# A change to a kernel

A Trainium2 kernel in raw Bass. Each change is traced through the code before it is run; then its result is given, and at the end why.

## The inputs

From the reference program:

~~~python
D_MODEL = 1024
BATCH = 1
SEQ = 256
DEPTH = 2
DN_ALPHA = (2.0 * DEPTH) ** 0.25
DN_BETA = (8.0 * DEPTH) ** -0.25
LN_EPS = 1e-5
NEG_INF = -1e30
D_FF = 256 * ((8 * D_MODEL // 3 + 255) // 256)
MACARON_WEIGHT = 0.5
CONV_CH = D_MODEL
CONV_WIDTH = 31
SSM_D_INNER = D_MODEL
SSM_HEAD_DIM = 64
SSM_HEADS = SSM_D_INNER // SSM_HEAD_DIM
SSM_GROUPS = 4
SSM_HEADS_PER_GROUP = SSM_HEADS // SSM_GROUPS
SSM_STATE = 128
SSM_CONV_WIDTH = 4
SSM_CHUNK = 256
SSM_CONV_DIM = SSM_D_INNER + 2 * SSM_GROUPS * SSM_STATE
NSA_HEAD_DIM = 64
NSA_HEADS = D_MODEL // NSA_HEAD_DIM
NSA_KV_HEADS = 4
NSA_GQA = NSA_HEADS // NSA_KV_HEADS
CMP_LEN = 32
CMP_STRIDE = 16
CMP_HIDDEN = 2 * NSA_HEAD_DIM
SEL_BLOCK = 64
N_SELECT = 16
WINDOW = 512
Q_BLOCK = 64
FORCED_SCORE = 1e4
ROPE_THETA = 10000.0
N_BRANCH = 3
A_IN = 2 * CONV_CH
B_IN = 2 * SSM_D_INNER + 2 * SSM_GROUPS * SSM_STATE + SSM_HEADS
C_IN = NSA_HEADS * NSA_HEAD_DIM + 6 * NSA_KV_HEADS * NSA_HEAD_DIM + 3 * NSA_HEADS
def setup_inputs(seed=0):
    out = dict(first_inputs(seed))
    for name, value in second_inputs(seed + 1).items():
        if name != "x":
            out[name + "_2"] = value
    return out
def setup_inputs(seed=0):
    import zlib
    import numpy as np
    out = dict(_drawn_inputs(seed))
    spreads = {}
    factors = {'ada_b': 8.0,
     'conv_a_b': 8.0,
     'norm_a_g': 8.0,
     'norm_a_b': 8.0,
     'ssm_conv_b': 8.0,
     'ssm_a_log': 2.668,
     'ssm_d': 6.433,
     'ssm_norm_w': 8.0,
     'cmp_pe_k': 8.0,
     'cmp_pe_v': 8.0,
     'cmp_k_w1': 8.0,
     'cmp_k_w2': 8.0,
     'cmp_v_w1': 4.925,
     'cmp_v_w2': 4.173,
     'norm_mix_2': 3.054,
     'att_q_norm_2': 8.0,
     'att_k_norm_2': 8.0,
     'att_sinks_2': 61.792,
     'm_head_norm_2': 7.019}
    for name, (base, spread) in spreads.items():
        noise = np.random.default_rng([zlib.crc32(name.encode()), seed]).standard_normal(out[name].shape)
        drawn = base * np.exp(spread * noise) if base else spread * noise
        out[name] = __import__('jax').numpy.asarray(drawn.astype(out[name].dtype))
    for name, factor in factors.items():
        out[name] = (out[name] * factor).astype(out[name].dtype)
    return out
~~~

## The kernel

This version passes the check below. Parts that the changes do not touch are left out, as marked.

~~~python
from contextlib import ExitStack
import numpy as np
import concourse.bass as bass
from concourse import mybir
F32 = mybir.dt.float32
F32R = mybir.dt.float32r
BF16 = mybir.dt.bfloat16
ALU = mybir.AluOpType
ACT = mybir.ActivationFunctionType
AX = mybir.AxisListType.X
P = 128
S = 256
D = 1024
ND = D // P
DEPTH = 2
RING = 9
HIGH = 3
FF = 2816
NF = FF // P
FF2 = 4096
NF2 = FF2 // P
TAPS_A, TAPS_B = 31, 4
NXB = 16
# ... lines 24 to 44 left out
C_ATT = C_SSM + 12
C_PC = C_ATT + 16
C_WO = C_PC + 8
C_FFN1 = C_WO + 8
N1 = C_FFN1 + 3 * NF
# ... lines 50 to 61 left out
N2 = E_FFN + 2 * NF2
def mix1(i):
    if i < C_CK:
        return i - C_MIX
    if i < C_PA:
# ... lines 67 to 72 stand in the diff
def gate_b(n):
    return C_SSM + 3 * (n // 2) + 2 * (n % 2)
def gate_c(n):
    return C_ATT + (n if n < 3 else 2 * n - 2)
# ... lines 77 to 83 stand in the diff
    for name, n in parts:
        out[name] = at
        at += n
    out["all"] = at
    return out
PAR1 = offsets([("ada_b", 72), ("ada_next", 16), ("ln_g", 24), ("ln_b", 24), ("aw", ND * TAPS_A), ("ab", 8), ("ag", 8), ("abb", 8),
                ("xw", NXB * TAPS_B), ("xb", NXB), ("nw", 8), ("dsk", 8), ("dtb", 1), ("alog", 1),
# ... lines 91 to 119 left out
    for par in range(2):
# ... lines 121 to 154 left out
class Modulation:
    def __init__(self, sem):
        self.landed = [sem(f"ada_landed{k}") for k in range(ND)]
# ... lines 158 to 163 left out
class Stream:
    def __init__(self, per_layer, landed, done, base=0):
        self.n, self.landed, self.done, self.base = per_layer, landed, done, base
    def first(self, l):
        return self.base + l * self.n
    def slot(self, l, i):
        return (self.first(l) + i) % RING
    def landed_value(self, l, i, rounds=0):
        return 16 * ((self.first(l) + i) // RING + 1 + rounds)
# ... lines 173 to 179 stand in the diff
    dtt=1, dttc=1, acs=1, acsc=1, xt=4, xdt=4, cb=4, cbm=4, bc=16, ee=16, arg=16, mm=16, yh=16, ysil=8, bnorm=8,
    cs=2, csr=2, cmx=2, cex=2, cp=2, ct=2, ptc=2, sc=16, nmx=16, ex=16, pr=16, tr=16, ptt=16, oc=4, vtt=2)
SIGNALS2 = dict(
    usq=16, uvar=2, usd=2, copied=11, hsq=4, hvar=9, hsd=9, qn=5, rotp=5, rope=5, dup=1,
    dupc=1, fexp=1, mt=1, rt=1, mtc=1, qk=4, qkm=4, bc=4, me=4, arg=4, ee=4, mm=4, num=4, absd=4, hh=4, hm=4,
    sc=4, nmx=4, ex=4, pr=4, tr=4, ptt=4, pv=4, oc=2, gcopy=8, outsg=1, outm=8, relu=NF2, hid=NF2, hidhi=NF2, hidlo=NF2, xres=8,
    umod=16, uhi=16, ulo=16, hi=2 * NF2 + MIX2, lo=NF2, lo_g=NF2 + MIX2, vtt=1, vtc=1)
SHARED = ("umod", "uhi", "ulo", "copied", "arg", "ee", "mm", "sc", "ex", "pr", "vtt")
# ... lines 188 to 191 left out
def memory(nc, ctx):
    def sb(name, n, dt=F32):
        return ctx.enter_context(nc.sbuf_tensor(name, [P, n], dt))
    def typed_twice(name, n):
        with nc.sbuf_tensor(name, [P, n], F32) as whole:
            pass
        return whole, sb(name + "_parts", n, F32R)
    m = Buffers()
    def tiles(a, n):
        return a.rearrange("p (n t) -> p n t", n=n)
    m.ring, m.low = typed_twice("ring", RING * 1024)
    m.high = sb("high", HIGH * 1024, F32R)
    h, hparts = typed_twice("h", ND * S)
    m.h, m.uhi = tiles(h[:], ND), tiles(hparts[:], ND)
    u, ulo = typed_twice("u", ND * S)
    m.u, m.ulo = tiles(u[:], ND), tiles(ulo[:], ND)
    eb = sb("eb", 2048)
    cmp_, cmp_parts = typed_twice("cmp", 2048)
    m.par2 = sb("par2", DEPTH * PAR2["all"])
    m.rs_h = sb("rs_h", S)
    m.entry = sb("entry", 96)
    m.ln_last = sb("ln_last", 16)
# ... lines 214 to 223 stand in the diff
    vt = sb("vt", 1024)
    gr = sb("gr", 512)
    vb = sb("vb", 1024)
    small = sb("small", 512)
    sg = sb("sg", 1024)
    st = sb("st", 512)
    m.con = sb("con", CON["all"])
    m.con_of = lambda name, n=P, at=0: m.con[:, CON[name] + at:CON[name] + at + n]
    m.conb = sb("conb", max(CON1["all"], CON2["all"]))
    m.par = sb("par", PAR1["all"])
    m.cvec = sb("cvec", 16)
    m.mod = sb("mod", 72)
    m.sc1 = sb("sc1", 24)
    m.raw = sb("raw", 24)
    m.raw_moved = sb("raw_moved", 16)
    m.zero = sb("zero", 512, BF16)
    m.eb, m.pt = eb, pt
    m.ada = [buf[:, k * 1024:(k + 1) * 1024] for buf, n in ((xc, 4), (z, 2), (qr, 2)) for k in range(n)]
# ... lines 242 to 245 left out
    m.uhi_ffn = tiles(acr[:], ND)
    m.sq = tiles(eb[:], ND)
    m.silu = tiles(pt[:, 0:768], 3)
    m.hid, m.hidlo = tiles(pt[:, 768:1536], 3), tiles(ptr[:, 768:1536], 3)
# ... lines 250 to 255 stand in the diff
    m.xdt = xp[:, 0:2048].rearrange("p (a f) -> p a f", a=2)
    m.yb = tiles(xp[:, 2048:4096], ND)
    m.xc = tiles(xc[:], NXB)
    m.pcmp = cmp_[:, 0:1024].rearrange("p (a h n) -> p a h n", a=2, h=16)
    m.ptc = cmp_[:, 1024:2048].rearrange("p (g t) -> p g t", g=4)
    m.z = tiles(z[:], ND)
    m.qr = tiles(qr[:], ND)
# ... lines 263 to 286 left out
    m.gate_a = tiles(pt[:, 2048:4096], ND)
    m.sq_a = m.gate_a
    m.gate_b_raw = [(kraw, sg)[n // 4][:, (n % 4) * S:(n % 4 + 1) * S] for n in range(8)]
    m.gate_b_halves = [tiles(kraw[:], 4), tiles(sg[:], 4)]
    m.gate_b = tiles(xc[:, 2048:4096], ND)
    m.gate_c = m.z
    m.gate2 = tiles(xp[:, 0:4096], 16)
# ... lines 294 to 299 left out
    m.mm = pt[:, 768:1536].rearrange("p (b t) -> p b t", b=2)
# ... lines 301 to 324 left out
    m.ps = ctx.enter_context(nc.psum_tensor("ps", [P, 8, 512], F32))
    return m
def chunk_of(m, i):
    at = ((m.first + i) % RING) * 1024
    return m.ring[:, at:at + 1024]
def chunk_tile(m, i, k, a=0, b=P):
    return chunk_of(m, i)[:, k * P + a:k * P + b]
def high_of(m, i):
    at = ((m.first + i) % HIGH) * 1024
    return m.high[:, at:at + 1024]
def low_of(m, i):
    at = ((m.first + i) % RING) * 1024
    return m.low[:, at:at + 1024]
def product3(mm, out, m, i, k, xh, xl, start, stop, cols=(0, P), **kw):
    a, b = k * P + cols[0], k * P + cols[1]
    hi, lo = high_of(m, i)[:, a:b], low_of(m, i)[:, a:b]
    mm(out, hi, xh, start=start, stop=False, **kw)
    mm(out, hi, xl, start=False, stop=False, **kw)
    return mm(out, lo, xh, start=False, stop=stop, **kw)
def two(ps, bank, a=0, n=256):
    return ps[:, bank, a:a + 2 * n].rearrange("p (n t) -> p n t", n=2)
def stream_weights(sp, m, source, stream):
    def load(c, it=0):
        src = source[bass.ds(c + it * RING, 1)].rearrange("a p n -> (a p) n")
        slot = stream.slot(0, c)
        sp.wait_ge(stream.done, stream.done_value(0, c - RING, it))
        sp.dma_start(m.ring[:, slot * 1024:(slot + 1) * 1024], src).then_inc(stream.landed[slot], 16)
# ... lines 352 to 360 left out
        last = mm(m.ps[:, 7, j:j + 1], m.ada_acc[:, j * P:(j + 1) * P], m.con_of("ones", 1), start=True, stop=True)
    last.then_inc(ada.columns, 1)
def modulation_rows(t, mm, m, ada, g):
    for k in range(ND):
        t.wait_ge(ada.landed[k], 16 * (g + 1))
# ... lines 366 to 371 left out
        last = nc.tensor.transpose(m.ps[:, 3, a * P:(a + 1) * P], m.ada_rows[:, a * P:(a + 1) * P], m.con_of("ident"))
    return last
def tensor1(nc, t, m, sem, stream, ada):
    ps, con = m.ps, m.con_of
    landed, done = stream.landed, stream.done
    mm = nc.tensor.matmul
    def layer(l):
        m.first = stream.first(l)
        at = lambda name, k: l * SIGNALS1[name] + k
        landed_at = lambda i, rounds=0: stream.landed_value(l, i, rounds)
        done_at = lambda i, rounds=0: stream.done_value(l, i, rounds)
        c1 = lambda name, n=P, at=0: m.conb[:, CON1[name] + at:CON1[name] + at + n]
        def low_made(i):
            if i < C_PA:
                t.wait_ge(sem["lo_g"], at("lo_g", NF + mix1(i) + 1))
            else:
                t.wait_ge(sem["lo_m"], at("lo_m", mix1(i) - FRONT + 1))
        def project(i, out):
            low_made(i)
            for k in range(ND):
                last = product3(mm, out, m, i, k, m.uhi[:, k], m.ulo[:, k], start=k == 0, stop=k == ND - 1)
# ... lines 393 to 403 left out
        def ffn(q, cb):
# ... lines 405 to 408 left out
            def up(i, f, fk):
                for c in range(2):
                    t.wait_ge(sem["lo"], at("lo", 2 * NF * q + 2 * fk + c + 1))
                    for k in range(ND):
                        last = product3(mm, ps[:, 4 + f % 3, c * S:(c + 1) * S], m, i + c, k, m.uhi_ffn[:, k], m.ulo[:, k],
                                        start=k == 0, stop=k == ND - 1)
                    last.then_inc(done, 1)
# ... lines 416 to 422 stand in the diff
                        if k == ND - 1:
                            last.then_inc(done, 1)
            def down(i, f, fk, last=False):
                t.wait_ge(sem["lo_g"], at("lo_g", q * (NF + FRONT) + fk + 1))
                t.wait_ge(sem["hidlo"], at("hidlo", q * NF + fk + 1))
                for n in range(ND):
                    x = product3(mm, ps[:, n // 2, (n % 2) * S:(n % 2 + 1) * S], m, i, n, m.hidhi[:, f % 3],
# ... lines 430 to 440 left out
            for f in range(19, NF):
# ... lines 442 to 447 left out
        unit = lambda j: 4 + j % 4
        j = 0
        for n in range(8):
            if n >= 4:
                t.wait_ge(sem["glu"], at("glu", n - 3))
            elif n == 3:
                t.wait_ge(sem["sg"], at("sg", 1))
            if n == 0:
                low_made(C_GLU + 1)
                for k in range(ND):
                    t.wait_ge(sem["ulo"], at("ulo", 8 + k + 1))
                    for c in range(2):
                        last = product3(mm, ps[:, unit(3 * c), c * S:(c + 1) * S], m, C_GLU + c, k, m.uhi[:, k], m.ulo[:, k],
# ... lines 461 to 510 left out
        def project_gate_a(n):
            if n == 0:
                t.wait_ge(sem["xconv"], at("xconv", NXB))
# ... lines 514 to 521 left out
        def out_product(i, out, src):
            t.wait_ge(landed[stream.slot(l, i)], landed_at(i))
            for k in range(ND):
                last = mm(out, chunk_tile(m, i, k), src[:, k], start=k == 0, stop=k == 7)
            last.then_inc(done, 1)
# ... lines 527 to 548 left out
        for b in range(2):
            t.wait_ge(sem["kpe"], at("kpe", b + 1))
            for c in range(2):
                i = C_CK + 2 * b + c
                t.wait_ge(landed[stream.slot(l, i)], landed_at(i))
# ... lines 554 to 614 left out
            t.wait_ge(sem["mm"], at("mm", h + 1))
# ... lines 616 to 620 left out
        for a in range(2):
            t.wait_ge(sem["xdt"], at("xdt", 2 * a + 2))
            for h in range(16):
                lo = 64 * (h % 2)
# ... lines 625 to 629 left out
        t.wait_ge(sem["outm"], at("outm", 3))
# ... lines 631 to 646 left out
        for h in range(16):
# ... lines 648 to 652 left out
            if h < 15:
                if r == 0:
                    if g == 0:
                        t.wait_ge(sem["csr"], at("csr", 2))
                    else:
                        t.wait_ge(sem["outm"], at("outm", 4 + g))
# ... lines 659 to 699 left out
        def scores(i):
# ... lines 701 to 704 left out
            for r in range(4):
                h = 4 * g + r
                lo = 64 * (h % 2)
                last = mm(score_view(ps, i, a)[:, place_of(r)], m.qr[lo:lo + 64, h // 2, a * P:(a + 1) * P],
                          m.kr[lo:lo + 64, b, g, 0:kl], start=True, stop=True)
# ... lines 710 to 720 left out
        def values(i2):
            g, a = i2 // 2, i2 % 2
            o = ps[:, 0, :].rearrange("p (i t) -> p i t", i=2)
            if a == 0:
                if g >= 1:
                    t.wait_ge(sem["oc"], at("oc", g))
# ... lines 727 to 737 left out
        def three_groups(n):
            i = C_PC + n
            t.wait_ge(landed[stream.slot(l, i)], landed_at(i))
            for k in range(6):
                mm(ps[:, 4 + n, 0:S], chunk_tile(m, i, k), m.oT[:, k], start=k == 0, stop=False)
        def last_group(n):
            i = C_PC + n
# ... lines 745 to 750 stand in the diff
        t.wait_ge(sem["outm"], at("outm", 8))
        t.wait_ge(sem["gcopy"], at("gcopy", 16))
        scores(0)
        scores(1)
# ... lines 755 to 759 left out
        for i in range(16):
# ... lines 761 to 767 left out
            elif i % 2 == 0 and i <= 10:
                t.wait_ge(sem["outm"], at("outm", 8 + i // 2))
                gate_product(2 + i // 2, 1)
            elif i % 2 == 1:
                if i <= 11:
                    t.wait_ge(sem["gcopy"], at("gcopy", 19 + i // 2))
                else:
                    t.wait_ge(sem["outm"], at("outm", 8 + i // 2))
                if i == 1:
                    t.wait_ge(sem["bnorm"], at("bnorm", 8))
                out_product(out_b(i // 2), ps[:, 1, 0:S], m.yb)
            if i == 14:
                t.wait_ge(sem["ex"], at("ex", 15))
                t.wait_ge(sem["oc"], at("oc", 3))
                three_groups(0)
            elif i == 15:
# ... lines 784 to 789 left out
        values(7)
        three_groups(3)
        t.wait_ge(sem["oc"], at("oc", 4))
        for n in range(4):
            last_group(n)
# ... lines 795 to 810 stand in the diff
        layer_norm((4,), m.h, m.u, 4, 5, ("resid", 16))
    for g in range(2):
        column_sums(t, mm, m, ada, g)
    for l in range(DEPTH):
        layer(l)
# ... lines 816 to 820 left out
def scalar1(nc, a, m, sem, stream, ada, par_source, aside, con_source, con_b, next_hi):
    ps, con = m.ps, m.con_of
    landed, done = stream.landed, stream.done
    act = nc.scalar.activation
    def layer(l):
        m.first = stream.first(l)
        at = lambda name, k: l * SIGNALS1[name] + k
        landed_at = lambda i, rounds=0: stream.landed_value(l, i, rounds)
        done_at = lambda i, rounds=0: stream.done_value(l, i, rounds)
        par = lambda name, at=0, n=1: m.par[:, PAR1[name] + at:PAR1[name] + at + n]
        bank = lambda j: 4 + j % 4
        def high(i, rounds=0):
            made = next_hi if i >= N1 and l == DEPTH - 1 else sem["hi"]
            act(high_of(m, i), chunk_of(m, i), ACT.Copy).then_inc(made, 1)
        def first_highs(cb):
            for i in range(cb, cb + HIGH):
                a.wait_ge(landed[stream.slot(l, i)], landed_at(i))
                high(i)
        def high_u(i, dst):
            for n in range(ND):
                a.wait_ge(sem["umod"], at("umod", 8 * i + n + 1))
                act(dst[:, n], m.u[:, n], ACT.Identity, bias=m.entry[:, 32 * i + 8 + n:32 * i + 9 + n])\
                    .then_inc(sem["uhi"], 1)
# ... lines 844 to 848 left out
        def later_high(i, rounds=0):
            a.wait_ge(landed[stream.slot(l, i)], landed_at(i, rounds))
            a.wait_ge(done, done_at(i - HIGH, rounds))
            high(i)
        def ffn(q, cb):
# ... lines 854 to 857 left out
            def hidden_high(f, fk):
                a.wait_ge(sem["hid"], at("hid", q * NF + fk + 1))
                act(m.hidhi[:, f % 3], m.hid[:, f % 3], ACT.Copy).then_inc(sem["hidhi"], 1)
# ... lines 861 to 895 left out
        for n in range(8):
# ... lines 897 to 901 left out
            if n == 0:
                a.wait_ge(ada.used, ND * (ada.group(l, 1) + 1))
                act(m.ada_rows, ps[:, 2, 0:S], ACT.Copy).then_inc(ada.rows, 1)
# ... lines 905 to 907 left out
        for n in range(8):
            later_high(C_XBC + 2 * n + 3)
            a.wait_ge(done, done_at(C_XBC + 2 * n + 1))
            act(m.xpad[:, 2 * n:2 * n + 2, TAPS_B - 1:], two(ps, bank(j)), ACT.Copy).then_inc(copied, 1)
            later_high(C_XBC + 2 * n + 4)
            j += 1
        for n in range(4):
            later_high(C_Z + 2 * n + 3)
            a.wait_ge(done, done_at(C_Z + 2 * n + 1))
            act(m.z[:, 2 * n:2 * n + 2], two(ps, bank(j)), ACT.Silu).then_inc(copied, 1)
# ... lines 918 to 924 left out
        for n in range(4):
            later_high(C_Q + 2 * n + 3)
            a.wait_ge(done, done_at(C_Q + 2 * n + 1))
            act(m.qr[:, 2 * n:2 * n + 2], two(ps, bank(j)), ACT.Copy, scale=0.125).then_inc(copied, 1)
# ... lines 929 to 947 left out
        for b in range(2):
            later_high(C_KS + 2 * b + 3)
            a.wait_ge(done, done_at(C_KS + 2 * b + 1))
            act(m.kraw[:, b], two(ps, bank(j)), ACT.Copy).then_inc(copied, 1)
# ... lines 952 to 955 left out
        for b in range(2):
            later_high(C_VS + 2 * b + 3)
            a.wait_ge(done, done_at(C_VS + 2 * b + 1))
            act(m.v_t[:, b], two(ps, bank(j)), ACT.Copy).then_inc(copied, 1)
# ... lines 960 to 967 left out
        def high_after(i, before):
            a.wait_ge(landed[stream.slot(l, i)], landed_at(i))
            a.wait_ge(done, done_at(before))
            high(i)
        def keep_gate_a(n):
# ... lines 973 to 975 left out
            act(m.gate_a[:, n], ps[:, 2 + n % 2, 0:S], ACT.Copy).then_inc(sem["gcopy"], 1)
        for n in range(NXB):
# ... lines 978 to 984 left out
            act(m.xc[:, n], m.xc[:, n], ACT.Silu).then_inc(sem["xsilu"], 1)
# ... lines 986 to 995 left out
        act(m.kcr, ps[:, bank(j), 0:60], ACT.Copy).then_inc(sem["kcr"], 1)
# ... lines 997 to 1007 left out
        act(m.decay_hi, ps[0:16, bank(j), S:2 * S], ACT.Copy).then_inc(sem["acsc"], 1)
# ... lines 1009 to 1018 left out
        for h in range(16):
# ... lines 1020 to 1027 left out
            if h % 2 == 1:
                n = h // 2
                a.wait_ge(done, done_at(gate_b(n)))
                act(m.gate_b_raw[n], ps[:, bank(s_unit + 2 + 8 * (h // 4) + (2 if n % 2 == 0 else 7 if h < 15 else 5)), 0:S],
                    ACT.Copy).then_inc(sem["gcopy"], 1)
                if n < 6:
                    high_after(gate_b(n + 2), gate_b(n))
                elif n == 6:
                    high_after(gate_c(0), gate_b(6))
                    high_after(gate_c(1), gate_b(6))
                else:
                    high_after(gate_c(2), gate_b(7))
        for k in range(2):
            a.wait_ge(sem["ct"], at("ct", k + 1))
            act(m.ptc[:, 2 * k:2 * k + 2], two(ps, bank(s_unit + 32 + k)), ACT.Copy).then_inc(sem["ptc"], 1)
# ... lines 1043 to 1058 left out
        def turned(i):
            k = (i // 2) % 2
            a.wait_ge(sem["tr"], at("tr", i + 1))
            if i >= 4:
                a.wait_ge(sem["pv"], at("pv", (i - 4) // 2 + 1))
            act(m.ptt[:, i % 4, 0:k + 1].rearrange("p k r q -> p k (r q)"), ps[:, 2:3 + k, :], ACT.Copy)\
# ... lines 1065 to 1071 stand in the diff
        exps(0)
        keep_gate(0, 1)
        keep_gate(1, 2)
        high_after(gate_c(3), gate_c(1))
        for i in range(16):
            if i + 1 < 16:
                exps(i + 1)
            if i % 2 == 0 and i <= 10:
                n = 2 + i // 2
                keep_gate(n, 1)
                if n < 6:
                    high_after(gate_c(n + 2), (gate_c(0), *(gate_c(k) for k in range(2, 5)))[n - 2])
                elif n == 7:
                    a.dma_start(m.h, aside).then_inc(sem["back"], 16)
# ... lines 1086 to 1096 stand in the diff
        ffn(1, C_FFN1)
        if l + 1 < DEPTH:
            a.wait_ge(sem["layer_done"], at("layer_done", 1))
            a.dma_start(m.par[:], par_source[l + 1]).then_inc(sem["par"], 16)
        squares(4, m.h, m.u, "cent", 24, 5)
    a.dma_start(m.par[:], par_source[0]).then_inc(sem["par"], 16)
    for l in range(DEPTH):
        layer(l)
def add_modulation(nc, v, m, ada, g, s, k):
    v.wait_ge(ada.landed[k], 16 * (g + 1))
# ... lines 1107 to 1110 left out
        last = nc.vector.tensor_scalar(m.ada_acc, m.ada[k], c, None, ALU.mult)
    else:
        last = nc.vector.scalar_tensor_tensor(m.ada_acc, m.ada[k], c, m.ada_acc, ALU.mult, ALU.add)
    last.then_inc(ada.used, 1)
    v.drain()
    if k == ND - 1:
        v.nop().then_inc(ada.summed, 1)
# ... lines 1118 to 1125 left out
    tt, ts = nc.vector.tensor_tensor, nc.vector.tensor_scalar
# ... lines 1127 to 1137 left out
def vector1(nc, v, m, sem, stream, ada, squared):
    ps, con = m.ps, m.con_of
    landed, done = stream.landed, stream.done
    tt, ts, stt = nc.vector.tensor_tensor, nc.vector.tensor_scalar, nc.vector.scalar_tensor_tensor
    def layer(l):
        m.first = stream.first(l)
        at = lambda name, k: l * SIGNALS1[name] + k
        landed_at = lambda i, rounds=0: stream.landed_value(l, i, rounds)
        done_at = lambda i, rounds=0: stream.done_value(l, i, rounds)
        par = lambda name, at=0, n=1: m.par[:, PAR1[name] + at:PAR1[name] + at + n]
        c1 = lambda name, n=P, at=0: m.conb[:, CON1[name] + at:CON1[name] + at + n]
        bank = lambda j: 4 + j % 4
        HIGHS = 3 * NF + MIX1
        def low(i, count):
            v.wait_ge(sem["hi"], at("hi", count))
            tt(low_of(m, i), chunk_of(m, i), high_of(m, i), ALU.subtract).then_inc(sem["lo"], 1)
# ... lines 1154 to 1159 left out
        def enter(i, src):
            for n in range(ND):
                stt(m.u[:, n], src[:, n], m.entry[:, 32 * i + n:32 * i + n + 1], m.rs_h[:], ALU.mult, ALU.mult)\
                    .then_inc(sem["umod"], 1)
                if n >= 1:
# ... lines 1165 to 1171 stand in the diff
        def whole_h(i):
            for n in range(ND):
                stt(m.h[:, n], m.h[:, n], m.entry[:, 32 * i + 16 + n:32 * i + 17 + n], m.rs_h[:], ALU.mult, ALU.mult)\
                    .then_inc(sem["whole"], 1)
        def residual(k0, i, place, ready, lows):
            v.wait_ge(sem["based"], at("based", i + 1))
            for n in range(ND):
                ready(n)
                lows(n)
                stt(m.h[:, n], place(n), gate(i, n), m.h[:, n], ALU.mult, ALU.add).then_inc(sem["resid"], 1)
        def centre(k, src, bank_, k0, dst=None):
            v.wait_ge(sem["mu"], at("mu", k + 1))
            for n in range(ND):
                tt((src if dst is None else dst)[:, n], src[:, n], ps[:, bank_, 0:S], ALU.subtract).then_inc(sem["cent"], 1)
        def inverse_root(k, rs=m.rs):
            v.wait_ge(sem["sd"], at("sd", k + 1))
            nc.vector.reciprocal(rs, m.sd)
            v.drain()
        def norm(at, bank_, dst=None):
            centre(at[0], m.h, bank_, 0, dst)
            inverse_root(at[1], m.rs_h[:])
        def low_mix(i):
            v.wait_ge(sem["hi"], at("hi", 3 * NF + mix1(i) + 1))
            tt(low_of(m, i), chunk_of(m, i), high_of(m, i), ALU.subtract).then_inc(sem["lo_m"], 1)
        def first_low(q, c):
# ... lines 1197 to 1202 stand in the diff
                tt(m.hid[:, f % 3], ps[:, b, S:2 * S], m.silu[:, f % 3], ALU.mult).then_inc(sem["hid"], 1)
            def hidden_low(f, fk):
                v.wait_ge(sem["hidhi"], at("hidhi", q * NF + fk + 1))
                tt(m.hidlo[:, f % 3], m.hid[:, f % 3], m.hidhi[:, f % 3], ALU.subtract)\
# ... lines 1207 to 1233 left out
            def ready(n):
                if n in (0, 2, 4):
                    v.wait_ge(sem["pairs"], at("pairs", 3 * q + n // 2 + 1))
                elif n == 6:
                    v.wait_ge(done, done_at(cb + 65))
# ... lines 1239 to 1245 left out
            v.wait_ge(sem["par"], at("par", 16))
# ... lines 1247 to 1256 left out
        def mix_group(it, k, bank_):
# ... lines 1258 to 1262 left out
            v.wait_ge(ada.landed[k], 16 * (g + 1))
# ... lines 1264 to 1268 left out
        def keep_last():
# ... lines 1270 to 1274 left out
            v.nop().then_inc(sem["layer_done"], 1)
# ... lines 1276 to 1291 left out
        def conv(dst, src, w, b, taps, lo, bank_, signal, beside=lambda k: None):
# ... lines 1293 to 1368 left out
        def add_branch(branch, n, y, chunk):
# ... lines 1370 to 1375 left out
            tt(m.merged[:, n], m.merged[:, n], g, ALU.add).then_inc(sem["outm"], 1)
        def first_branch(n, chunk, b):
            v.wait_ge(done, done_at(chunk))
            tt(m.merged[:, n], ps[:, b, 0:S], m.gate_a[:, n], ALU.mult).then_inc(sem["outm"], 1)
# ... lines 1380 to 1429 left out
        def compressed_maxima():
# ... lines 1431 to 1434 left out
            for a in range(2):
                p = m.pcmp[:, a, :, 0:CMP]
                tt(p, p, wide(m.cst[:, 0, a], 16, CMP), ALU.subtract).then_inc(sem["cmx"], 1)
# ... lines 1438 to 1456 left out
        for h in range(16):
# ... lines 1458 to 1461 left out
            tt(m.mm[:, h % 2], m.ee[:, h % 2], m.cbm[:, g % 2], ALU.mult).then_inc(sem["mm"], 1)
# ... lines 1463 to 1471 left out
            elif h == 3:
                affine(nc, v, m, 2, par("ln_g", 8, 8), par("ln_b", 8, 8))
            elif h == 4:
                compressed_factors()
            elif h == 6:
# ... lines 1477 to 1479 left out
            if h in (2, 4, 6, 8, 10, 12):
                low_mix(gate_b(h // 2 + 1))
            elif h == 14:
                low_mix(gate_c(0))
                low_mix(gate_c(1))
        skip_and_gate(6, 8)
        low_mix(gate_c(2))
# ... lines 1487 to 1494 left out
        def weights(i):
# ... lines 1496 to 1501 left out
            ff = f.rearrange("p (q i) -> p q i", q=2)
            tt(ff, ff, gate, ALU.mult)
            v.drain()
            for r in range(4):
# ... lines 1506 to 1511 stand in the diff
        for n in range(ND):
            stt(m.yb[:, n], m.yb[:, n], par("nw", n), m.rs, ALU.mult, ALU.mult).then_inc(sem["bnorm"], 1)
        for i in range(16):
            weights(i)
            if i + 2 < 16:
                maxima(i + 2)
            if i == 0:
                low_mix(gate_c(3))
            elif i in (1, 3, 5, 7):
# ... lines 1521 to 1537 stand in the diff
        for k in range(ND):
            add_modulation(nc, v, m, ada, g, g, k)
        keep_columns(nc, v, m, ada, g)
    v.wait_ge(sem["par"], 16)
    tt(m.mod[:, 0:16], m.raw[:, 8:24], m.par[:, PAR1["ada_b"]:PAR1["ada_b"] + 16], ALU.add)
# ... lines 1543 to 1546 left out
    for n in range(ND):
        stt(m.h[:, n], m.h[:, n], m.ln_last[:, n:n + 1], m.rs_h[:], ALU.mult, ALU.mult).then_inc(sem["whole"], 1)
# ... lines 1549 to 1551 left out
def gpsimd1(nc, g, m, sem, stream, ada, ada_source):
    def load(group, k):
        g.dma_start(m.ada[k], ada_source[bass.ds(group * ND + k, 1)].rearrange("a p n -> (a p) n"))\
            .then_inc(ada.landed[k], 16)
# ... lines 1556 to 1558 left out
    for k in range(ND):
        g.dma_start(m.ada[k], ada_source[k]).then_inc(ada.landed[k], 16)
    for k in range(ND):
        g.wait_ge(ada.used, k + 1)
        g.dma_start(m.ada[k], ada_source[ND + k]).then_inc(ada.landed[k], 16)
    def layer(l):
        m.first = stream.first(l)
        at = lambda name, k: l * SIGNALS1[name] + k
        def low(i):
            g.wait_ge(sem["hi"], at("hi", 3 * NF + mix1(i) + 1))
            nc.gpsimd.tensor_tensor(low_of(m, i), chunk_of(m, i), high_of(m, i), ALU.subtract)\
                .then_inc(sem["lo_g"], 1)
        def low_down(i, q, fk):
            g.wait_ge(sem["hi"], at("hi", (3 * NF + MIX1) * q + (3 * NF if i == (C_FFN0, C_FFN1)[q] + 65 else 3 * fk + 5)))
            nc.gpsimd.tensor_tensor(low_of(m, i), chunk_of(m, i), high_of(m, i), ALU.subtract)\
                .then_inc(sem["lo_g"], 1)
# ... lines 1575 to 1593 left out
        def load_late(k):
# ... lines 1595 to 1598 left out
            g.dma_start(m.ada_late[k], ada_source[third * ND + k]).then_inc(ada.landed[k], 16)
# ... lines 1600 to 1616 left out
        g.wait_ge(sem["umod"], at("umod", 17))
# ... lines 1618 to 1621 left out
    tt, ts, stt = nc.vector.tensor_tensor, nc.vector.tensor_scalar, nc.vector.scalar_tensor_tensor
# ... lines 1623 to 1639 left out
def tensor2(nc, t, m, sem, stream, pairs, con_b):
    ps, con = m.ps, m.con_of
    landed, done = stream.landed, stream.done
    mm = nc.tensor.matmul
    def layer(l):
        m.first = stream.first(l)
        at = lambda name, k: at2(l, name, k)
        landed_at = lambda i, rounds=0: stream.landed_value(l, i, rounds)
        done_at = lambda i, rounds=0: stream.done_value(l, i, rounds)
        c2 = lambda name, n=P, at=0: m.conb[:, CON2[name] + at:CON2[name] + at + n]
        unit = lambda j: 4 + j % 4
        def project(i, out):
            t.wait_ge(sem["lo_g"], at("lo_g", i + 1))
# ... lines 1653 to 1662 left out
        def pair(i, j):
# ... lines 1664 to 1666 left out
        t.wait_ge(sem["lo_g"], at("lo_g", E_Q + 2))
        for k in range(ND):
            t.wait_ge(sem["ulo"], at("ulo", k + 1))
# ... lines 1670 to 1745 left out
        def scores(i):
# ... lines 1747 to 1749 left out
            for r in range(4):
                lo = 64 * (r % 2)
# ... lines 1752 to 1796 left out
        def scale_side(h):
            lo = 64 * (h % 2)
# ... lines 1799 to 1810 left out
            t.wait_ge(sem["mm"], at("mm", h + 1))
# ... lines 1812 to 1820 left out
        def branch(k4):
# ... lines 1822 to 1826 left out
            else:
                t.wait_ge(sem["outm"], at("outm", k4 - 3))
            i = E_BR + k4
            t.wait_ge(landed[stream.slot(l, i)], landed_at(i))
# ... lines 1831 to 1842 left out
        t.wait_ge(sem["oc"], at("oc", 2))
# ... lines 1844 to 1861 left out
        t.wait_ge(sem["outm"], at("outm", 8))
        for q in range(4):
            for c in range(2):
                i = E_OUT + 2 * q + c
                t.wait_ge(landed[stream.slot(l, i)], landed_at(i))
# ... lines 1867 to 1875 left out
        def up(i, f, fk):
            t.wait_ge(sem["lo"], at("lo", fk + 1))
# ... lines 1878 to 1881 left out
        def down(i, f, fk, last=False):
            t.wait_ge(sem["lo_g"], at("lo_g", MIX2 + fk + 1))
# ... lines 1884 to 1890 left out
        t.wait_ge(sem["lo"], at("lo", 1))
        for k in range(ND):
            t.wait_ge(sem["ulo"], at("ulo", 8 + k + 1))
# ... lines 1894 to 1906 left out
def scalar2(nc, a, m, sem, stream, whole):
    ps, con = m.ps, m.con_of
    landed, done = stream.landed, stream.done
    act = nc.scalar.activation
    def layer(l):
        m.first = stream.first(l)
        at = lambda name, k: at2(l, name, k)
        landed_at = lambda i, rounds=0: stream.landed_value(l, i, rounds)
        done_at = lambda i, rounds=0: stream.done_value(l, i, rounds)
        par = lambda name, at=0, n=1: m.par2[:, l * PAR2["all"] + PAR2[name] + at:l * PAR2["all"] + PAR2[name] + at + n]
        bank = lambda j: 4 + j % 4
        def high(i):
            act(high_of(m, i), chunk_of(m, i), ACT.Copy).then_inc(sem["hi"], 1)
        def later_high(i, rounds=0):
            a.wait_ge(landed[stream.slot(l, i)], landed_at(i, rounds))
            a.wait_ge(done, done_at(i - HIGH, rounds))
            high(i)
# ... lines 1924 to 1934 left out
        def high_u(i, dst):
            for n in range(ND):
                a.wait_ge(sem["umod"], at("umod", 8 * i + n + 1))
                act(dst[:, n], m.u[:, n], ACT.Copy).then_inc(sem["uhi"], 1)
# ... lines 1939 to 1965 left out
        act(m.va_t, ps[:, bank(j), 0:S], ACT.Copy).then_inc(copied, 1)
        later_high(E_V + 3)
        j += 1
        def value_copy(q, j):
            later_high(E_VM + 2 * q + 3)
            a.wait_ge(done, done_at(E_VM + 2 * q + 1))
            act(m.vm_t[:, q], two(ps, bank(j)), ACT.Copy).then_inc(copied, 1)
# ... lines 1973 to 1976 left out
        def pair_copy(i, dst, b):
            later_high(i + 3)
            a.wait_ge(done, done_at(i + 1))
            act(dst, two(ps, b), ACT.Copy).then_inc(copied, 1)
# ... lines 1981 to 1989 left out
        def output_gate(q, b):
            later_high(E_OM + 2 * q + 3)
            a.wait_ge(done, done_at(E_OM + 2 * q + 1))
            act(m.om[:, 2 * q:2 * q + 2], two(ps, b), ACT.Sigmoid).then_inc(copied, 1)
# ... lines 1994 to 2001 left out
        def gate_copy(k, bank_):
# ... lines 2003 to 2005 left out
            act(m.gate2[:, 2 * k:2 * k + 2], two(ps, bank_), ACT.Copy).then_inc(sem["gcopy"], 1)
# ... lines 2007 to 2010 left out
        act(m.ka, two(ps, bank(20)), ACT.Copy).then_inc(sem["dupc"], 1)
# ... lines 2012 to 2024 left out
        def heads_out(g):
            a.wait_ge(sem["pv"], at("pv", 2 * g + 2))
            act(m.att[:, 2 * g:2 * g + 2], two(ps, g), ACT.Copy).then_inc(sem["oc"], 1)
# ... lines 2028 to 2066 left out
        for i in range(E_FFN, E_FFN + HIGH):
            a.wait_ge(landed[stream.slot(l, i)], landed_at(i))
# ... lines 2069 to 2074 left out
        def hidden_high(f, fk):
            a.wait_ge(sem["hid"], at("hid", fk + 1))
            act(m.hidhi[:, f % 3], m.hid[:, f % 3], ACT.Copy).then_inc(sem["hidhi"], 1)
# ... lines 2078 to 2097 left out
def vector2(nc, v, m, sem, stream, pairs, con_b):
    ps, con = m.ps, m.con_of
    landed, done = stream.landed, stream.done
    tt, ts, stt = nc.vector.tensor_tensor, nc.vector.tensor_scalar, nc.vector.scalar_tensor_tensor
    def layer(l):
        m.first = stream.first(l)
        at = lambda name, k: at2(l, name, k)
        landed_at = lambda i, rounds=0: stream.landed_value(l, i, rounds)
        done_at = lambda i, rounds=0: stream.done_value(l, i, rounds)
        par = lambda name, at=0, n=1: m.par2[:, l * PAR2["all"] + PAR2[name] + at:l * PAR2["all"] + PAR2[name] + at + n]
        c2 = lambda name, n=P, at=0: m.conb[:, CON2[name] + at:CON2[name] + at + n]
        bank = lambda j: 4 + j % 4
        def rms(k, gain, uhi):
# ... lines 2111 to 2113 left out
            for n in range(ND):
                stt(m.u[:, n], m.h[:, n], par(gain, n), m.rs, ALU.mult, ALU.mult).then_inc(sem["umod"], 1)
# ... lines 2116 to 2118 left out
        def low_u(k, n, uhi):
            v.wait_ge(sem["uhi"], at("uhi", 8 * k + n + 1))
            tt(m.ulo[:, n], m.u[:, n], uhi[:, n], ALU.subtract).then_inc(sem["ulo"], 1)
# ... lines 2122 to 2137 left out
        tt(w(6), w(5), w(2), ALU.subtract).then_inc(sem["mt"], 1)
# ... lines 2139 to 2158 left out
        def maxima(i):
# ... lines 2160 to 2175 left out
            v.nop().then_inc(sem["nmx"], 1)
# ... lines 2177 to 2213 left out
            tt(m.mm[:, h % 2], m.ee[:, h % 2], m.qkm[:, h % 2], ALU.mult).then_inc(sem["mm"], 1)
# ... lines 2215 to 2226 left out
        for b in range(2):
            for q in range(4):
# ... lines 2229 to 2238 left out
                last.then_inc(sem["outm"], 1)
                j += 1
        def low(i, count):
            v.wait_ge(sem["hi"], at("hi", MIX2 + count))
            tt(low_of(m, i), chunk_of(m, i), high_of(m, i), ALU.subtract).then_inc(sem["lo"], 1)
# ... lines 2244 to 2269 left out
        for q in range(4):
# ... lines 2271 to 2274 left out
            tt(m.h[:, 2 * q:2 * q + 2], two(ps, q), m.h[:, 2 * q:2 * q + 2], ALU.add).then_inc(sem["xres"], 1)
    for l in range(DEPTH):
        layer(l)
def gpsimd2(nc, g, m, sem, stream):
    def layer(l):
        m.first = stream.first(l)
        at = lambda name, k: at2(l, name, k)
        def low_down(i, count):
            g.wait_ge(sem["hi"], at("hi", MIX2 + count))
            nc.gpsimd.tensor_tensor(low_of(m, i), chunk_of(m, i), high_of(m, i), ALU.subtract)\
                .then_inc(sem["lo_g"], 1)
        for i in range(MIX2):
            g.wait_ge(sem["hi"], at("hi", i + 1))
            nc.gpsimd.tensor_tensor(low_of(m, i), chunk_of(m, i), high_of(m, i), ALU.subtract)\
                .then_inc(sem["lo_g"], 1)
# ... lines 2290 to 2298 left out
def build(nc, x, c, con, con1, con2, stream1, ada_w, stream2, par1, par2, aside, out):
    with ExitStack() as ctx:
        m = memory(nc, ctx)
        sem = lambda name: ctx.enter_context(nc.semaphore(name))
        sem1 = {name: sem("a_" + name) for name in SIGNALS1}
        first = Stream(N1, [sem(f"landed{s}") for s in range(RING)], sem("done"))
# ... lines 2305 to 2307 left out
        inputs, ready, silu_c, stored, con_b = sem("inputs"), sem("ready"), sem("silu_c"), sem("stored"), sem("con_b")
# ... lines 2309 to 2324 left out
        def _(t):
            t.wait_ge(inputs, 80)
            t.wait_ge(ready, 2)
            t.nop().then_inc(first.done, RING)
# ... lines 2329 to 2331 left out
        def _(a):
            a.wait_ge(inputs, 80)
            nc.scalar.activation(m.cvec[:, 0:8], m.cvec[:, 8:16], ACT.Silu).then_inc(silu_c, 1)
            scalar1(nc, a, m, sem1, first, ada, par1, aside, con2, con_b, sem2["hi"])
            scalar2(nc, a, m, sem2, second, sem1["whole"])
        @block.vector
        def _(v):
# ... lines 2339 to 2345 left out
            nc.vector.memset(m.vb, 0.0).then_inc(ready, 2)
# ... lines 2347 to 2481 left out
~~~

## The check

Each version is built for the chip and then run in the instruction-level simulator with its race detector on. The run must end, and the outputs must be finite and agree with the reference within bounds. A version can fail by a data race, a semaphore race, a deadlock, NaN or inf, wrong values, a read of memory that it has not written, or a refusal by the build. The simulator fills memory that was never written with NaN and refuses most reads of bytes that still belong to an earlier tile. The race detector takes semaphore waits and drains, with what follows from them, as order. Queue order serves between TensorE's matmuls and transposes, except in the row-tile case below; on another engine it does not order a compute instruction's write after an earlier compute instruction's read, whatever the distance. It also counts as data races, when nothing orders them, two engines on one PSUM bank and 32-partition quadrant, reads included; two matmuls from different row tiles of one tiling mode into one bank and quadrant; and two Pool instructions in which different Q7 cores both read or both write the same 16 partitions, the cores being counted from each operand's start partition. A wait on an engine's compute instruction covers its earlier compute instructions. Most reads of SBUF or PSUM bytes last written under another tensor's name are refused, padding included.

## Change 1, to the kernel above

~~~diff
--- before.py
+++ after.py
@@ -67,6 +67,8 @@
         return C_CK - C_MIX + [gate_a(n) for n in (6, 7)].index(i)
     if i < C_ATT:
         return FRONT + [gate_b(n) for n in range(8)].index(i)
+    if i >= C_PC:
+        return FRONT + 16 + i - C_SPLIT
     return FRONT + 8 + [gate_c(n) for n in range(8)].index(i)
 def gate_a(n):
     return C_GA + n + (4 if n >= 6 else 0)
@@ -77,7 +79,9 @@
 def out_b(n):
     return C_ATT + (2 * n + 3 if n < 6 else n + 8)
 FRONT = C_CK - C_MIX + 2
-MIX1 = FRONT + 16
+C_SPLIT = C_PC + 4
+SPLIT = C_FFN1 - C_SPLIT
+MIX1 = FRONT + 16 + SPLIT
 MIX2 = E_BR
 def offsets(parts):
     at, out = 0, {}
@@ -173,7 +177,7 @@
     def done_value(self, l, i, rounds=0):
         return self.first(l) + i + 1 + RING + rounds * RING
 SIGNALS1 = dict(
-    layer_done=1, par=16, umod=24, uhi=24, ulo=24, hi=6 * NF + MIX1, lo=4 * NF, lo_m=MIX1 - FRONT, lo_g=2 * NF + FRONT,
+    layer_done=1, par=16, umod=24, uhi=36, ulo=36, hi=6 * NF + MIX1, lo=4 * NF, lo_m=MIX1 - FRONT, lo_g=2 * NF + FRONT,
     aside=16, back=16, whole=24, based=3, pairs=6, silu=2 * NF, hid=2 * NF, hidhi=2 * NF, hidlo=2 * NF, resid=24, mu=4, cent=32,
     sq=40, var=5, sd=5, sg=8, glu=8, copied=23, aconv=8, xconv=16, xsilu=16, kpe=2, rotp=12, rope=12,
     gelu=1, kc1=1, kcr=1, kc2=1, kcmp=1, vb=1, vbc=1, anrs=8, anorm=8, pv=8, outsg=3, gcopy=24, outm=24, dtexp=1, dtv=1,
@@ -214,10 +218,10 @@
     pt, ptr = typed_twice("pt", 4096)
     ap_ = sb("ap", ND * (S + TAPS_A - 1))
     ac, acr = typed_twice("ac", ND * S)
-    xp = sb("xp", NXB * (S + TAPS_B - 1))
-    xc = sb("xc", NXB * S)
+    xp, xp_parts = typed_twice("xp", NXB * (S + TAPS_B - 1))
+    xc, xc_parts = typed_twice("xc", NXB * S)
     z = sb("z", ND * S)
-    qr = sb("qr", ND * S)
+    qr, qr_parts = typed_twice("qr", ND * S)
     kv, kvr = typed_twice("kv", 2048)
     kraw = sb("kraw", 1024)
     kr = sb("kr", 2048)
@@ -250,6 +254,8 @@
     m.hidhi = tiles(ptr[:, 1536:2304], 3)
     m.apad = tiles(ap_[:], ND)
     m.merged = tiles(ap_[:, 0:ND * S], ND)
+    m.oT_hi, m.oT_lo = tiles(xp_parts[:, 0:2048], ND), tiles(qr_parts[:], ND)
+    m.merged_hi, m.merged_lo = tiles(xp_parts[:, 2048:4096], ND), tiles(xc_parts[:, 0:2048], ND)
     m.ac = tiles(ac[:], ND)
     m.oT = m.ac
     m.xpad = tiles(xp[:], NXB)
@@ -416,7 +422,7 @@
             def up_first(i):
                 t.wait_ge(sem["lo"], at("lo", 2 * NF * q + 2))
                 for k in range(ND):
-                    t.wait_ge(sem["ulo"], at("ulo", 16 * q + k + 1))
+                    t.wait_ge(sem["ulo"], at("ulo", 28 * q + k + 1))
                     for c in range(2):
                         last = product3(mm, ps[:, 4 + 2 * c, c * S:(c + 1) * S], m, i + c, k, m.uhi_ffn[:, k], m.ulo[:, k],
                                         start=k == 0, stop=k == ND - 1, skip_group_check=True)
@@ -745,6 +751,13 @@
             for k in range(6, ND):
                 last = mm(ps[:, 4 + n, 0:S], chunk_tile(m, i, k), m.oT[:, k], start=False, stop=k == ND - 1)
             last.then_inc(done, 1)
+        def split_output(i, out, xh, xl, ready):
+            t.wait_ge(sem["lo_m"], at("lo_m", mix1(i) - FRONT + 1))
+            for k in range(ND):
+                if ready is not None:
+                    t.wait_ge(sem["ulo"], at("ulo", ready(k)))
+                last = product3(mm, out, m, i, k, xh[:, k], xl[:, k], start=k == 0, stop=k == ND - 1)
+            last.then_inc(done, 1)
         def gate_product(n, bank):
             project(gate_c(n), ps[:, bank, 0:S]).then_inc(done, 1)
         t.wait_ge(sem["ptc"], at("ptc", 2))
@@ -795,16 +808,14 @@
         j = 4
         for n in range(4, 8):
             t.wait_ge(sem["outm"], at("outm", 13 + n))
-            out_product(C_PC + n, ps[:, unit(j), 0:S], m.oT)
+            split_output(C_PC + n, ps[:, unit(j), 0:S], m.oT_hi, m.oT_lo, (lambda k: 16 + k // 2 + 1) if n == 4 else None)
             j += 1
-        t.wait_ge(sem["outm"], at("outm", 24))
         for n in range(8):
-            if n >= 4:
+            if n < 4:
+                t.wait_ge(sem["outm"], at("outm", 21 + n))
+            else:
                 t.wait_ge(sem["resid"], at("resid", 5 + n))
-            t.wait_ge(landed[stream.slot(l, C_WO + n)], landed_at(C_WO + n))
-            for k in range(ND):
-                last = mm(ps[:, unit(j), 0:S], chunk_tile(m, C_WO + n, k), m.merged[:, k], start=k == 0, stop=k == 7)
-            last.then_inc(done, 1)
+            split_output(C_WO + n, ps[:, unit(j), 0:S], m.merged_hi, m.merged_lo, (lambda k: 20 + k + 1) if n == 0 else None)
             j += 1
         layer_norm((3,), m.h, m.u, 0, 1, ("resid", 8))
         ffn(1, C_FFN1)
@@ -1065,7 +1076,11 @@
                 .then_inc(sem["ptt"], 1)
         def heads_out(g):
             a.wait_ge(sem["pv"], at("pv", 2 * g + 2))
+            act(m.oT_hi[:, 2 * g:2 * g + 2], two(ps, 0), ACT.Copy).then_inc(sem["uhi"], 1)
             act(m.oT[:, 2 * g:2 * g + 2], two(ps, 0), ACT.Copy).then_inc(sem["oc"], 1)
+        def merged_high(n):
+            a.wait_ge(sem["outm"], at("outm", 16 + n + 1))
+            act(m.merged_hi[:, n], m.merged[:, n], ACT.Copy).then_inc(sem["uhi"], 1)
         def keep_gate(n, bank_):
             a.wait_ge(done, done_at(gate_c(n)))
             act(m.gate_c[:, n], ps[:, bank_, 0:S], ACT.Copy).then_inc(sem["gcopy"], 1)
@@ -1086,11 +1101,20 @@
             turned(i)
             if i % 4 == 0 and i:
                 heads_out(i // 4 - 1)
+            if i in (12, 13, 14):
+                high_after(C_SPLIT + i - 12, gate_c(i - 7))
         heads_out(3)
         a.drain()
         act(m.gate_c[:], m.gate_c[:], ACT.Sigmoid).then_inc(sem["outsg"], 1)
         whole_h(1)
-        first_highs(C_FFN1)
+        for n in range(4):
+            merged_high(n)
+        for n in range(4, 8):
+            if n < 7:
+                later_high(C_SPLIT + n - 1)
+            merged_high(n)
+        for i in range(C_SPLIT + 6, C_FFN1 + HIGH):
+            later_high(i)
         if l == DEPTH - 1:
             a.dma_start(m.conb[:, 0:CON2["all"]], con_source).then_inc(con_b, 16)
         squares(3, m.h, m.u, "cent", 16, 1)
@@ -1165,7 +1189,7 @@
                     low_of_u(i, n - 1)
             low_of_u(i, ND - 1)
         def low_of_u(i, n):
-            v.wait_ge(sem["uhi"], at("uhi", 8 * i + n + 1))
+            v.wait_ge(sem["uhi"], at("uhi", (0, 8, 28)[i] + n + 1))
             hi = (m.uhi if i == 1 else m.uhi_ffn)[:, n]
             stt(m.ulo[:, n], m.u[:, n], m.entry[:, 32 * i + 8 + n:32 * i + 9 + n], hi, ALU.add, ALU.subtract)\
                 .then_inc(sem["ulo"], 1)
@@ -1197,6 +1221,8 @@
             low((C_FFN0, C_FFN1, N1)[q] + c, (0, HIGHS, SIGNALS1["hi"])[q] + c + 1)
         def ffn(q, cb, keep, next_low):
             enter(2 * q, m.h)
+            if q == 1:
+                first_low(1, 2)
             def hidden(f, fk):
                 v.wait_ge(sem["silu"], at("silu", q * NF + fk + 1))
                 b = 6 if isinstance(fk, int) and fk == 0 else 4 + f % 3
@@ -1506,6 +1532,13 @@
                 p = m.e[:, i % 2, r, 0:P * (a + 1)]
                 last = ts(p, p, f[:, r:r + 1], None, ALU.mult)
             last.then_inc(sem["pr"], 1)
+        def heads_low(g):
+            v.wait_ge(sem["oc"], at("oc", g + 1))
+            pair = slice(2 * g, 2 * g + 2)
+            tt(m.oT_lo[:, pair], m.oT[:, pair], m.oT_hi[:, pair], ALU.subtract).then_inc(sem["ulo"], 1)
+        def merged_low(n):
+            v.wait_ge(sem["uhi"], at("uhi", 20 + n + 1))
+            tt(m.merged_lo[:, n], m.merged[:, n], m.merged_hi[:, n], ALU.subtract).then_inc(sem["ulo"], 1)
         maxima(0)
         maxima(1)
         inverse_root(2)
@@ -1521,17 +1554,32 @@
                 low_mix(gate_c(4 + i // 2))
             if i % 2 == 1:
                 add_branch(1, i // 2, ps[:, 1, 0:S], out_b(i // 2))
+            if i in (6, 10, 14):
+                heads_low(i // 4 - 1)
+            if i in (13, 14, 15):
+                low_mix(C_SPLIT + i - 13)
         j = 0
         v.wait_ge(sem["back"], at("back", 16))
         whole_h(1)
+        heads_low(3)
         for n in range(8):
             add_branch(2, n, ps[:, bank(j), 0:S], C_PC + n)
+            if n >= 1:
+                merged_low(n - 1)
+            if n == 7:
+                merged_low(7)
+            if n >= 4:
+                low_mix(C_SPLIT + n - 1)
             j += 1
         def lows(n):
-            if n in (3, 4, 6):
-                first_low(1, (3, 4, 6).index(n))
+            if n in range(1, 6):
+                low_mix(C_SPLIT + 6 + n)
+            elif n == 6:
+                first_low(1, 0)
         residual(8, 1, lambda n: ps[:, bank(8 + n), 0:S], lambda n: v.wait_ge(done, done_at(C_WO + n)), lows)
-        norm((2, 3), 0)
+        centre(2, m.h, 0, 0)
+        first_low(1, 1)
+        inverse_root(3, m.rs_h[:])
         ffn(1, C_FFN1, keep_last, (lambda c: first_low(2, c)) if l + 1 < DEPTH else (lambda c: None))
         norm((3, 4), 4)
     for g in range(2):
~~~

### Trace

1. The hunks, in order.
- `mix1`: chunks from `C_PC` up map to `FRONT + 16 + i - C_SPLIT`.
- `C_SPLIT = C_PC + 4`, `SPLIT` = 4 + 8 = 12, `MIX1` grows by 12, and with it `hi` and `lo_m`.
- `SIGNALS1`: `uhi` and `ulo` go from 24 to 36.
- `xp`, `xc`, `qr` become `typed_twice`: an F32 name and an F32R name `_parts` over the same bytes.
- New views: `oT_hi` = `xp_parts[0:2048]`, `oT_lo` = `qr_parts`, `merged_hi` = `xp_parts[2048:4096]`, `merged_lo` = `xc_parts[0:2048]`.
- `up_first`: `ulo` offset `28 * q`.
- `split_output`: `product3` on ring slots, `high` slots, `lo_m`, `ulo`, `done`.
- Last four `C_PC` chunks and eight `C_WO` chunks use it; the `outm` 24 wait becomes `outm` 21+n; the `landed` waits go.
- ScalarE: extra copy in `heads_out` from bank 0, `merged_high`, twelve more highs; `first_highs(C_FFN1)` replaced.
- VectorE: `low_of_u` offsets, `heads_low`, `merged_low`, twelve `low_mix`, three `first_low(1, ·)` moved.

2. Counts. `uhi` per layer: 16 from `high_u(0)`, `high_u(1)`; 17–20 from `heads_out`; 21–28 from `merged_high`; 29–36 from `high_u(2)`. `merged_low(n)` waits 21+n, `low_of_u(2, n)` waits 29+n. `ulo`: `heads_low` gives 17–20, `merged_low` 21–28, `enter(2)` 29–36. `ready(k)` = 17 + k//2 matches pair g = k//2; 21+k matches `merged_low(k)`. `high_u` still waits on `umod` 8i+n+1, which is unchanged at 24. All totals are 36.

3. `hi` and `lo_m`. Write S for `C_SPLIT`; `C_WO` = S+4, `C_FFN1` = S+12. ScalarE makes S, S+1, S+2 in the loop, S+3..S+5 for n = 4..6, then S+6..S+14. Chunk S+x is high number 3·NF + FRONT + 16 + x + 1, as `low_mix` waits; `C_FFN1` is HIGHS + 1, as `first_low(1, 0)` waits. VectorE lows: S..S+2 at i = 13..15, S+3..S+6 at n = 4..7, S+7..S+11 in `lows(1..5)`, in order, giving `lo_m` 17..28 as `split_output` waits. `lo_m` implies `hi`, which implies `landed`, so the removed `landed` waits are covered.

4. `high` slots. Does `high(S+x)` overwrite a slot still read? It waits for `done` of `gate_c(5+x)`. `gate_c(5..7)` = `C_ATT`+8, +10, +12, slots relative to `C_ATT` mod 3: 2, 1, 0. S = `C_ATT`+20: slots 2, 0, 1. `high(S+1)` lands on the slot of `gate_c(7)`, at ScalarE i = 13, with a wait on `done_at(gate_c(6))` = `C_ATT`+10. The product of `gate_c(7)` reads slot 0 at TensorE i = 10. ScalarE, however, ran `keep_gate(7, 1)` at i = 10, which opens with `a.wait_ge(done, done_at(gate_c(7)))`. That earlier wait orders all three highs after every gate product and, through `low_made`, after the `low_mix` reads. Later highs use `done_at(i - HIGH)`, the same slot's last user.

5. Ring progress. `high(S+2)` at ScalarE i = 14 needs `landed` of `C_ATT`+22, which needs `done` of `C_ATT`+13 = `out_b(5)`, TensorE i = 11. `high(S+1)` needs `C_ATT`+12, `high(S)` `C_ATT`+11 (i = 9). None depends on later ScalarE work.

6. Tail order for cycles. `add_branch(2, n)` gives `outm` 17+n. VectorE n = 0..3 need `last_group`, which needs `oc` 4; `merged_low(0..2)` need `merged_high`, which follow ScalarE `whole_h(1)` (body left out). TensorE S needs `outm` 17, `ulo` 20, `lo_m` 17: all earlier on VectorE. ScalarE n = 4: `later_high(S+3)` needs `done(S)`; `merged_high(4)` needs `outm` 21, from VectorE n = 4, which needs only `done(S)` and `merged_low(2)`. n = 5: S+4 needs `done(S+1)`, which needs `outm` 18. n = 7: `merged_high(7)` needs `outm` 24, issued before `merged_low(6)`, `merged_low(7)`. `low_mix(S+6)` needs `high(S+6)`, hence `done(S+3)`, already past. `C_WO`+0 = S+4 needs `ulo` 28, issued before `low_mix(S+6)`. In `residual`: `ready(1)` = `done(S+5)`, `low(S+7)` needs `done(S+4)`; `ready(5)` = `done(S+9)` needs `lo_m(S+9)` from `lows(3)` and `resid` 10. `high(S+13)`, `high(S+14)` need `done(S+10)`, `done(S+11)`, with lows from `lows(4)`, `lows(5)`. `first_low(1, 1)` follows `centre`; `squares(3)` follows the highs and feeds `sd`. `first_low(1, 2)` after `enter` waits on a high made long before. No cycle appears; the `lo` order 0, 1, 2 is kept.

7. PSUM. `C_WO`+n, n < 4, writes bank 4+n, last read by `add_branch(2, 4+n)`, which signals `outm` 21+n: waited. The extra copy in `heads_out` reads bank 0 ahead of the `oc` copy on ScalarE, and a wait on `oc` covers the earlier instruction, so `values` stays ordered.

8. `oT_hi` over `xdt` (`xp[0:2048]`). TensorE's reads of `xdt` precede `values`, whose `pv` `heads_out` waits on. VectorE's accesses precede `weights`, which lead to `pv`. Written under `xp_parts`, read under `xp_parts` by `heads_low` after `oc`.

9. `merged_hi` over `yb` (`xp[2048:4096]`). Last reader is `out_product(out_b(7))` at TensorE i = 15; `add_branch(1, 7)` waits on it and gives `outm` 16; `merged_high(0)` waits for `outm` 17. Ordered.

10. `merged_lo` over `xc[0:2048]`; `gate_b` is the upper half and untouched. The lower half holds the convolved x, read in the state-space part before `bnorm`. VectorE's own reads are covered through `uhi`, `outm`. Whether `ada_late` or another left-out view lies here is not printed.

11. `oT_lo` over `qr`. `heads_low(g)` writes tiles 2g, 2g+1 at i = 6, 10, 14 and, for g = 3, after the loop. `scores` reads `m.qr[.., h // 2]` with h = 4g+r: tiles 2g, 2g+1 of its own group. The mapping of i to g is left out; with `values(i2)` at g = i2//2 and `turned` at k = (i//2)%2, group g spans i = 4g..4g+3. `oc` g+1 follows `pv` 2g+2, which follows those scores on TensorE, so no later score of this layer reads those tiles. If `ada_late` lay in `qr`, the live queries would already conflict.

12. Names in the next layer. Layer 1 reads `xpad` with its three padding columns per tile. `act(m.xpad[:, .., TAPS_B - 1:])` writes only columns 3 onward. In the passing code `xdt` and `yb` already overwrite these bytes under `xp` with non-zero data, so the padding has to be rezeroed every layer under `xp`; that line is left out. Tile 15's padding is at 3885..3887, inside 0..4096, so all sixteen are affected alike. `qr` and `xc` are rewritten whole by the `ada` loads or by the projections before being read. Uses of these buffers by the second stack are left out.

13. Operands. ScalarE Copy from PSUM into F32R and VectorE subtract into F32R have the form of `high` and `hidden_low`; the subtract now has an F32R second input as `high_of` is. `merged` and `oT` are F32 SBUF at partition 0. `typed_twice` frees then reallocates, so space does not grow. `oT_hi + oT_lo` reconstructs `oT`; values stay within the precision of the other split products.

14. Weighing. Counts agree, no cycle was found, and each overwrite has a wait. The riskiest new access is `high(S+1)` onto the slot of `gate_c(7)`, closed by the wait in `keep_gate(7, 1)`. Residual risk lies in left-out readers of `xp`, `xc`, `qr` under the old names, and in unseen loads into `xc`. The forecast is a pass.

Verdict before the run: it passes the check (chance of passing: 66 in 100).

### Result

The version passed the check. It also gave the right result on a Trainium2 chip.

## Why change 1 passed

A near version failed with a data race:

~~~text
RaceCondition: Single-core race (core 0)
READ(ac) without proper synchronization with prior op WRITE(ac) which is Activation instruction #465, but this READ is only synchronized with Activation instructions through #464.
Prior Instruction I-15672 : ACT Activation wait:S[a_pv]>=8 out=[dt.float32@ac_set+1536:[[2048, 128], [1, 512]]] in=[dt.float32@ps_set:[[4096, 128], [1, 512]], 0, 1, 0] func=ActivationFunctionType.Copy 
[cut]
~~~

From that version to this one:

~~~diff
--- before.py
+++ after.py
@@ -1077,7 +1077,6 @@
         def heads_out(g):
             a.wait_ge(sem["pv"], at("pv", 2 * g + 2))
-            act(m.oT[:, 2 * g:2 * g + 2], two(ps, 0), ACT.Copy)
             act(m.oT_hi[:, 2 * g:2 * g + 2], two(ps, 0), ACT.Copy).then_inc(sem["uhi"], 1)
-            a.nop().then_inc(sem["oc"], 1)
+            act(m.oT[:, 2 * g:2 * g + 2], two(ps, 0), ACT.Copy).then_inc(sem["oc"], 1)
         def merged_high(n):
             a.wait_ge(sem["outm"], at("outm", 16 + n + 1))
@@ -1223,4 +1222,6 @@
         def ffn(q, cb, keep, next_low):
             enter(2 * q, m.h)
+            if q == 1:
+                first_low(1, 2)
             def hidden(f, fk):
                 v.wait_ge(sem["silu"], at("silu", q * NF + fk + 1))
@@ -1533,5 +1534,5 @@
             last.then_inc(sem["pr"], 1)
         def heads_low(g):
-            v.wait_ge(sem["uhi"], at("uhi", 16 + g + 1))
+            v.wait_ge(sem["oc"], at("oc", g + 1))
             pair = slice(2 * g, 2 * g + 2)
             tt(m.oT_lo[:, pair], m.oT[:, pair], m.oT_hi[:, pair], ALU.subtract).then_inc(sem["ulo"], 1)
@@ -1572,12 +1573,12 @@
             j += 1
         def lows(n):
-            if n >= 1:
-                if n < 6:
-                    low_mix(C_SPLIT + 6 + n)
-                else:
-                    first_low(1, n - 6)
+            if n in range(1, 6):
+                low_mix(C_SPLIT + 6 + n)
+            elif n == 6:
+                first_low(1, 0)
         residual(8, 1, lambda n: ps[:, bank(8 + n), 0:S], lambda n: v.wait_ge(done, done_at(C_WO + n)), lows)
-        first_low(1, 2)
-        norm((2, 3), 0)
+        centre(2, m.h, 0, 0)
+        first_low(1, 1)
+        inverse_root(3, m.rs_h[:])
         ffn(1, C_FFN1, keep_last, (lambda c: first_low(2, c)) if l + 1 < DEPTH else (lambda c: None))
         norm((3, 4), 4)
~~~

The exposed place is the hand-over of `oT` from ScalarE to its readers. In this version `heads_out` ends with `act(m.oT[:, 2 * g:2 * g + 2], two(ps, 0), ACT.Copy).then_inc(sem["oc"], 1)`. The increment sits on the write of `oT` itself. By the check's stated rule, a wait on that instruction also covers the earlier `oT_hi` copy. `heads_low` and TensorE's `last_group` both wait on `oc`.

The near version left the `oT` copy without an increment and raised `oc` with `a.nop().then_inc(sem["oc"], 1)`. The message names a write of `ac` (`m.oT = m.ac`) at offset 1536, 512 wide, after `pv>=8`: tiles 6 and 7, so `heads_out(3)`. Its reader was ordered only through #464, one short of #465.

The reader is cut from the message. It is likely the `last_group` matmul after `at("oc", 4)`. The near `heads_low` waited on `uhi`, raised by the later `oT_hi` copy, which covers #465.

The rule comes from the Trainium skill, "PSUM — Partial Sum Buffer". A nop runs on the sequencer and waits only for dispatch, so its increment is no completion signal. Message and page agree. The near version on a chip: not run. The kernel before the change was protected because its single `oT` copy carried `oc`.

The trace in hindsight. The forecast was right. Steps 7 and 8 decided it: a wait on `oc` covers the earlier `oT_hi` copy. Step 7 names "the `oc` copy" in passing, but the trace did not weigh that `oc` is attached to the `oT` write, the property the near version lacked. Step 14 ranked `high(S+1)` as the riskiest access instead. Step 4 closes that access correctly through `keep_gate(7, 1)`.

No step about order or counts is shown false. Step 13 is inexact: `high` copies from the SBUF ring, so it is no model for the PSUM source of the new copy in `heads_out`; the pass settles that operand form.

Steps 6, 10, 11 and 12 rested on left-out lines: ScalarE's `whole_h`, `ada_late`, the group mapping in `scores`, and the rezeroing of the `xpad` padding. VectorE's uses of `xdt`, in step 8, are also unprinted. The simulator pass settles these doubts for the checker, including reads under the old names `xp`, `xc` and `qr`. The chip run gave the right result.

To carry over. When a second copy is added beside a signalled one in raw Bass, check that each consumer's semaphore is incremented by the producing engine instruction or a later engine instruction on that queue, or behind a drain of that engine or a wait that covers the copy. An increment on a bare trailing `nop` does not mark completion.
